# A change to a kernel

A Trainium2 kernel in Tile for eight cores. Each change is traced through the code before it is run; then its result is given, and at the end why.

## The inputs

From the reference program:

~~~python
D_MODEL = 1024
BATCH = 1
SEQ = 256
DEPTH = 2
N_META = 16
N_EVEN = (DEPTH + 1) // 2
N_ODD = DEPTH // 2
EPS = 1e-6
CONV_CH = D_MODEL // 2
CONV_WIDTH = 31
SB_HEADS = 8
SB_HEAD_DIM = 64
SB_WIDTH = SB_HEADS * SB_HEAD_DIM
Q_BLOCK = 128
EVEN_IN = 2 * CONV_CH + 3 * SB_WIDTH
EVEN_MIX = CONV_CH + SB_WIDTH
LRU_WIDTH = 1408
LRU_BLOCKS = 16
LRU_BLOCK_DIM = LRU_WIDTH // LRU_BLOCKS
LRU_CONV_WIDTH = 4
LRU_C = 8.0
D_FF = 2688
N_EXPERTS = 8
TOP_K = 2
D_FF_EXPERT = 3584
kernel_name = 'hybrid_conv_stickbreak_rglru_moe'
~~~

The reference program's inputs, by name, type and shape, before any split over the cores:

~~~text
x: bfloat16 [1, 256, 1024]
meta_tokens: bfloat16 [16, 1024]
mix_norm_even: bfloat16 [1, 1024]
w_in_even: bfloat16 [1, 1024, 2560]
conv_w: bfloat16 [1, 31, 512]
conv_b: bfloat16 [1, 512]
conv_ln_g: bfloat16 [1, 512]
conv_ln_b: bfloat16 [1, 512]
q_norm_g: bfloat16 [1, 64]
k_norm_g: bfloat16 [1, 64]
w_out_even: bfloat16 [1, 1024, 1024]
ffn_norm_even: bfloat16 [1, 1024]
ffn_w_gate: bfloat16 [1, 1024, 2688]
ffn_w_up: bfloat16 [1, 1024, 2688]
ffn_w_down: bfloat16 [1, 2688, 1024]
mix_norm_odd: bfloat16 [1, 1024]
w_in_odd: bfloat16 [1, 1024, 2816]
lru_conv_w: bfloat16 [1, 4, 1408]
lru_conv_b: bfloat16 [1, 1408]
gate_r_w: bfloat16 [1, 16, 88, 88]
gate_r_b: bfloat16 [1, 1408]
gate_i_w: bfloat16 [1, 16, 88, 88]
gate_i_b: bfloat16 [1, 1408]
lru_lambda: bfloat16 [1, 1408]
w_out_odd: bfloat16 [1, 1408, 1024]
ffn_norm_odd: bfloat16 [1, 1024]
router_w: bfloat16 [1, 1024, 8]
moe_w_gate: bfloat16 [1, 8, 1024, 3584]
moe_w_up: bfloat16 [1, 8, 1024, 3584]
moe_w_down: bfloat16 [1, 8, 3584, 1024]
~~~

## The kernel

This version passes the check below. Parts that the changes do not touch are left out, as marked.

~~~python
import numpy as np
import ml_dtypes
import concourse.bass as bass
from concourse import mybir
AF = mybir.ActivationFunctionType
ALU = mybir.AluOpType
# ... lines 7 to 12 stand in the diff
LNEXP = "natural_log_exp_and_others"
T = 272
NT = 34
CAP = 256
def input_shard_spec():
    return {
        "conv_w": (None, None, ALL),
        "conv_b": (None, ALL),
        "ffn_w_gate": (None, None, ALL),
        "ffn_w_up": (None, None, ALL),
        "ffn_w_down": (None, ALL, None),
# ... lines 24 to 35 left out
def _constants():
# ... lines 37 to 45 left out
    cols["iota"] = np.broadcast_to(np.arange(CAP)[None], (128, CAP)).astype(np.float32)
    cols["valid"] = ((p < NT) & ~((p < 16) & (np.arange(8)[None] == 0))).astype(np.float32)
# ... lines 48 to 50 left out
    for k, v in cols.items():
        off[k] = (o, v.shape[1])
        o += v.shape[1]
        arrays.append(v)
    return off, np.concatenate(arrays, axis=1).astype(ml_dtypes.bfloat16), np.eye(128).astype(ml_dtypes.bfloat16)
def kernel(tc, ins, outs):
    nc = tc.nc
    sy, ac, ve, po, pe = nc.sync, nc.scalar, nc.vector, nc.gpsimd, nc.tensor
    out = outs[0]
    pid = nc.partition_id()
    SYNC = mybir.DependencyInfo(mybir.DependencyClass.Sync, mybir.DependencyReason.DATA)
    off, carr, iarr = _constants()
    ctab = nc.inline_tensor(carr, name="ctab")
    itab = nc.inline_tensor(iarr, name="itab")
    def after(late, early):
        tc.add_manual_dep(late.ins, early.ins.name, SYNC, reason="pace")
    with (
        tc.sbuf_pool(name="cst", bufs=1) as cst,
        tc.sbuf_pool(name="big", bufs=1) as big,
        tc.psum_pool(name="ps", bufs=7) as psp,
        tc.psum_pool(name="pw", bufs=1) as pswarm,
        tc.manual_schedule(),
    ):
        def bank(dt=F32):
            return psp.tile([128, 512 if dt == F32 else 1024], dt, name="bank")
        MU, MD, R0 = 57344, 2 * 57344, 3 * 57344
        LAY = {
# ... lines 78 to 86 stand in the diff
                LAY[nm] = base
                base += (size + 31) // 32 * 32
            return base
        lay(R0, ("junk", 2048), ("sq", 544), ("rq", 1088), ("qh", 1088), ("zc", 1728), ("sp", 864), ("ww", 864),
# ... lines 91 to 101 stand in the diff
                if name in LAY:
                    return big.tile(shape, dt, name=name, offset=LAY[name])
                return cst.tile(shape, dt, name=name)
        act = wts = Arena()
        ident = cst.tile([128, 128], BF, name="ident")
        C = cst.tile([128, carr.shape[1]], BF, name="C")
        xt = act.tile([128, 3, 1024], BF, name="xt")
# ... lines 109 to 114 stand in the diff
        rwf = cst.tile([128, 8, 8], F32, name="rwf")
        def cc(name, rows=128, lo=0, n=None):
            o, w = off[name]
# ... lines 118 to 136 stand in the diff
                out=win[:, :, slot * 64:(slot + 1) * 64],
# ... lines 138 to 148 stand in the diff
            po.dma_start(out=vecB[r:r + n, 0:w_], in_=ins[nm][0].rearrange("(r c) -> r c", c=w_))
        po.dma_start(out=vecB[48:56, 0:88], in_=ins["lru_conv_w"][0].rearrange("j (b c) -> (j b) c", c=88))
        T_ = {}
        mgt, mut, mdt = [None] * 7, [None] * 7, [None] * 14
        def simple(nm, shape, view, src):
            def go():
                if nm not in T_:
                    T_[nm] = wts.tile(shape, BF, name=nm)
                return view(T_[nm]), src
            return go
        def gu(fc, kh, t):
            def go():
                lst, nm, o = ((mgt, "moe_w_gate", 0), (mut, "moe_w_up", MU))[t]
                if lst[fc] is None:
                    lst[fc] = big.tile([128, 8, 512], BF, name=f"{nm}{fc}", offset=o + fc * 8192)
                src = ins[nm][0, 0, kh * 512:(kh + 1) * 512, fc * 512:(fc + 1) * 512]
                return lst[fc][:, kh * 4:(kh + 1) * 4, :], src.rearrange("(k p) f -> p k f", p=128)
            return go
        def down(fp):
            def go():
                mdt[fp] = big.tile([128, 2, 1024], BF, name=f"md{fp}", offset=MD + fp * 4096)
                src = ins["moe_w_down"][0, 0, fp * 256:(fp + 1) * 256, :]
                return mdt[fp][:], src.rearrange("(f p) n -> p f n", p=128)
            return go
        wod, wid = ins["w_out_even"], ins["w_in_odd"]
        loads = []
        for h in range(2):
            for q in range(2):
                loads.append(simple("wo", [128, 8, 1024], lambda t, h=h, q=q: t[h * 64:(h + 1) * 64, q * 4:(q + 1) * 4, :],
                                    wod[0, h * 512 + q * 256:h * 512 + (q + 1) * 256, :].rearrange("(r p) n -> p r n", p=64)))
        for nm, inm in (("fg", "ffn_w_gate"), ("fu", "ffn_w_up")):
            loads.append(simple(nm, [128, 8, 336], lambda t: t[:], ins[inm][0].rearrange("(k p) f -> p k f", p=128)))
        loads.append(simple("fd", [112, 3, 1024], lambda t: t[:], ins["ffn_w_down"][0].rearrange("(k p) n -> p k n", p=112)))
        for h, base in ((1, 1408), (0, 0)):
            loads.append(simple("wio", [128, 8, 352], lambda t, h=h: t[:, :, h * 176:(h + 1) * 176],
                                wid[0, :, bass.ds(pid * 176 + base, 176)].rearrange("(k p) c -> p k c", p=128)))
        n_early = len(loads)
        loads.append(simple("woo", [88, 2, 1024], lambda t: t[:], ins["w_out_odd"][0].rearrange("(k p) n -> p k n", p=88)))
        loads.append(simple("gr", [88, 2, 88], lambda t: t[:], ins["gate_r_w"][0].rearrange("b i j -> i b j")))
        loads.append(simple("gi", [88, 2, 88], lambda t: t[:], ins["gate_i_w"][0].rearrange("b i j -> i b j")))
        loads.append(lambda: (rw[:], ins["router_w"][0].rearrange("(k p) e -> p k e", p=128)))
        loads += [gu(fc, kh, t) for fc in range(6) for kh in range(2) for t in range(2)]
        loads += [down(fp) for fp in (8, 9, 10, 11)]
        loads += [gu(6, kh, t) for kh in range(2) for t in range(2)]
        loads += [down(fp) for fp in (12, 13, 2, 3, 4, 5, 6, 7, 0, 1)]
        load_at = [0]
        def prefetch(n, dep):
            for i in range(n):
                if load_at[0] < len(loads):
                    o, src = loads[load_at[0]]()
                    load_at[0] += 1
                    d = sy.dma_start(out=o, in_=src)
                    if i == 0 and dep is not None:
                        after(d, dep)
        def exchange(dst, src, **pattern):
            shared = dict(shared_ins=[src], shared_outs=[dst]) if "reduce" in pattern else dict(shared_outs=[dst])
            with tc.collective(replica_groups=GROUPS, sems=1, **shared) as col:
                (recv,) = col.sems
                inc = col.remote_dma_broadcast_einops(dst, src, remote_sem=recv, **pattern)
                col.wait_inc(recv, inc, acquire=[dst])
# ... lines 209 to 216 stand in the diff
        c512 = cst.tile([64, 64], BF, name="c512")
        nones = cst.tile([128, 128], BF, name="nones")
# ... lines 219 to 228 stand in the diff
        junk2 = act.tile([128, 1024], BF, name="junk2")
        upad = act.tile([128, 304], BF, name="upad")
        vtok = act.tile([128, 3, 64], BF, name="vtok")
        xn = act.tile([128, 3, 1024], BF, name="xn")
        selw = act.tile([128, 528], BF, name="selw")
        sel = act.tile([128, 3, NT], BF, name="sel")
        ve.memset(ssq[:], 1.0)
        ve.memset(cd[:], 1.0 / 1024)
        ve.memset(c512[:], 1.0 / 512)
        ve.memset(nones[:], -1.0)
        ve.memset(upad[:], 0.0)
        ve.memset(vtok[:], 0.0)
        ve.memset(selw[:], 0.0)
# ... lines 242 to 256 stand in the diff
                o = i * T
                pe.transpose(b[:, o:o + 128], xn[:, 0, k * 128:(k + 1) * 128], idt())
                pe.transpose(b[:, o + 128:o + 256], xn[:, 1, k * 128:(k + 1) * 128], idt())
# ... lines 260 to 275 stand in the diff
        for k in range(8):
            pe.matmul(G2[:, 0:T], win[:, k, 128:256], xT[:, k, :], start=k == 0, stop=k == 7)
        sq = act.tile([128, T], BF, name="sq")
        ac.activation(sq[:], G1[:, 0:T], AF.Square)
        mq = bank()
        pe.matmul(mq[:, 0:T], cc("bd64"), sq[:], start=True, stop=True)
        vps = bank()
        for i, (o, n) in enumerate(((0, 128), (128, 128), (256, 16))):
            for k in range(8):
                pe.matmul(vps[0:n, i * 64:(i + 1) * 64], xT[:, k, o:o + n], win[:, k, 256:320], start=k == 0, stop=k == 7)
# ... lines 286 to 288 left out
        ve.tensor_scalar(out=sg[:], in0=G2[64:128, 0:T], scalar1=-40.0, scalar2=None, op0=ALU.max)
        ac.activation(sg[:], sg[:], AF.Exp, scale=-1.0)
        qh = act.tile([64, 2, T], BF, name="qh")
        ve.scalar_tensor_tensor(out=qh[:, 0, :], in0=G1[0:64, 0:T], scalar=gq8[:], in1=rq[0:64, :], op0=ALU.mult, op1=ALU.mult)
        ve.tensor_tensor(out=qh[:, 1, :], in0=G1[64:128, 0:T], in1=rq[64:128, :], op=ALU.mult)
        ac.activation(sg[:], sg[:], AF.Ln, bias=1.0)
        ac.activation(sg[:], sg[:], AF.Exp, scale=-1.0)
        zz = bank()
        W = 432
        pe.matmul(zz[:, 0:W], idt(), cc("mask"), start=True, stop=False, skip_group_check=True)
        pe.matmul(zz[:, 0:272], qh[:, 1, 0:128], qh[:, 0, :], start=False, stop=False, skip_group_check=True)
        pe.matmul(zz[:, 272:416], qh[:, 1, 128:256], qh[:, 0, 128:272], start=False, stop=False, skip_group_check=True)
        pe.matmul(zz[0:16, 416:432], qh[:, 1, 256:272], qh[:, 0, 256:272], start=False, stop=True, skip_group_check=True)
        zc = act.tile([128, W], F32, name="zc")
        sp = act.tile([128, W], BF, name="sp")
        ve.tensor_scalar(out=zc[:], in0=zz[:, 0:W], scalar1=40.0, scalar2=None, op0=ALU.min)
        ac.activation(zc[:], zc[:], AF.Exp)
        ac.activation(zc[:], zc[:], AF.Ln, bias=1.0)
        ve.tensor_tensor(out=upad[0:64, 30:30 + T], in0=G2[0:64, 0:T], in1=sg[:], op=ALU.mult)
        po.tensor_copy(out=upad[64:128, 29:29 + T], in_=upad[0:64, 30:30 + T])
        ve.tensor_copy(out=vtok[:, 0:2, :], in_=vps[:, 0:128].rearrange("p (s d) -> p s d", d=64))
        ve.tensor_copy(out=vtok[0:16, 2, :], in_=vps[0:16, 128:192])
        xo = bank()
        for m in range(8):
            for i, n in ((0, 128), (1, 128), (2, 16)):
# ... lines 314 to 331 stand in the diff
        pe.matmul(ops[64:128, 256:272], vtok[:, 2, :], ww[:, 416:432], start=False, stop=True, skip_group_check=True)
        vb = bank(BF)
        pe.transpose(vb[:, 0:64], vecB[:, :], idt(64, 64))
        ac.copy(mix[64:128, :], ops[64:128, 0:T])
# ... lines 336 to 341 stand in the diff
        warm(10)
        lm = bank()
        for r in range(8):
            pe.matmul(lm[0:64, 0:NT], c512[:], mixr[0:64, r, :], start=r == 0, stop=r == 7)
        warm(2)
        xc = act.tile([64, 8, NT], F32, name="xc")
        b1 = ve.tensor_tensor(out=xc[:], in0=mixr[0:64, :, :], in1=lm[0:64, 0:NT].unsqueeze(1).to_broadcast([64, 8, NT]), op=ALU.subtract)
        prefetch(3, b1)
        wo = T_["wo"]
        lsq = act.tile([64, 8, NT], BF, name="lsq")
        ac.activation(lsq[:], xc[:], AF.Square)
        lv = bank()
        for r in range(8):
            pe.matmul(lv[0:64, 0:NT], c512[:], lsq[:, r, :], start=r == 0, stop=r == 7)
        warm(6)
        ve.tensor_tensor(out=xc[:], in0=xc[:], in1=vTB[0:64, 24:32].unsqueeze(2).to_broadcast([64, 8, NT]), op=ALU.mult)
        lrs = act.tile([64, NT], F32, name="lrs")
        rsqrt_small(lrs[:], lv[0:64, 0:NT], lrs[:])
        ac.preload_act_table_set("silu_and_others")
        ve.tensor_tensor(out=xc[:], in0=xc[:], in1=lrs[:].unsqueeze(1).to_broadcast([64, 8, NT]), op=ALU.mult)
        ve.tensor_tensor(out=xc[:], in0=xc[:], in1=vTB[0:64, 32:40].unsqueeze(2).to_broadcast([64, 8, NT]), op=ALU.add)
        ac.activation(mixr[0:64, :, :], xc[:], AF.Silu)
        ac.preload_act_table_set(LNEXP)
        wps = bank()
# ... lines 366 to 369 left out
        ve.tensor_tensor(out=h1[:], in0=wps[:, 0:T].rearrange("p (m t) -> p m t", t=NT), in1=xown[:], op=ALU.add)
        def norm_stats(h, name):
            sq = act.tile([128, 8, NT], BF, name="sqn" + name)
            ac.activation(sq[:], h[:], AF.Square)
            st = bank()
            for m in range(8):
                pe.matmul(st[:, 0:NT], cd[:], sq[:, m, :], start=m == 0, stop=m == 7)
            rs = act.tile([128, NT], F32, name="rs" + name)
            rsqrt_small(rs[:], st[:, 0:NT], rs[:])
            return rs
        def norm(h, g0, name, dt=BF):
            hg = act.tile([128, 8, NT], F32, name="hg" + name)
            ve.tensor_tensor(out=hg[:], in0=h[:], in1=vTB[:, g0:g0 + 8].unsqueeze(2).to_broadcast([128, 8, NT]), op=ALU.mult)
            rs = norm_stats(h, name)
            hn = act.tile([128, 8, NT], dt, name="hn" + name)
            ve.tensor_tensor(out=hn[:], in0=hg[:], in1=rs[:].unsqueeze(1).to_broadcast([128, 8, NT]), op=ALU.mult)
            return hn
        def gather_all(hn, name):
            hall = act.tile([128, 8, 8, NT], BF, name="hall" + name)
# ... lines 389 to 405 stand in the diff
        po.memset(Pm[:], 0.0)
        fg, fu, fd = T_["fg"], T_["fu"], T_["fd"]
        hid = act.tile([112, 3, T], BF, name="hid")
        for f in range(3):
            gp, up = bank(), bank()
            for k in range(8):
                pe.matmul(gp[0:112, 0:T], fg[:, k, f * 112:(f + 1) * 112], hall1[:, :, k, :], start=k == 0, stop=k == 7)
            for k in range(8):
                pe.matmul(up[0:112, 0:T], fu[:, k, f * 112:(f + 1) * 112], hall1[:, :, k, :], start=k == 0, stop=k == 7)
            sl = act.tile([112, T], F32, name=f"sl{f}")
            b2 = ac.activation(sl[:], gp[0:112, 0:T], AF.Silu)
            if f == 0:
                prefetch(9, b2)
            ve.tensor_tensor(out=hid[:, f, :], in0=sl[:], in1=up[0:112, 0:T], op=ALU.mult)
        ac.preload_act_table_set(LNEXP)
        send1 = act.tile([128, 8, 8, NT], BF, name="send1")
        for m in range(8):
            dp = bank()
            for f in range(3):
                pe.matmul(dp[:, 0:T], fd[:, f, m * 128:(m + 1) * 128], hid[:, f, :], start=f == 0, stop=f == 2)
            srcv = dp[:, 0:T].rearrange("p (s t) -> p s t", t=NT)
            if m % 2 == 0:
                ve.tensor_copy(out=send1[:, :, m, :], in_=srcv)
            else:
                ac.copy(send1[:, :, m, :], srcv)
        warm(14)
        h2, b3 = reduce_to_owner(send1, h1, "2")
        prefetch(1, b3)
        hn2 = norm(h2, 8, "2")
        ac.preload_act_table_set("gelu_apprx_tanh_and_others")
        hall2 = gather_all(hn2, "2")
        warm(14)
        wio, woo, gr, gi = T_["wio"], T_["woo"], T_["gr"], T_["gi"]
        xpad = act.tile([88, 2, 3 + T], BF, name="xpad")
        po.memset(xpad[:], 0.0)
# ... lines 441 to 508 stand in the diff
            else:
                ac.copy(send2[:, :, m, :], srcv)
        warm(14)
        h3, b5 = reduce_to_owner(send2, h2, "3")
        prefetch(2, b5)
        hn3 = norm(h3, 16, "3", F32)
        hb3 = act.tile([128, 8, NT], BF, name="hb3")
        ac.copy(hb3[:], hn3[:])
        po.tensor_copy(out=rwf[:], in_=rw[:])
        lp = bank()
        for m in range(8):
            pe.matmul(lp[0:NT, 0:8], hn3[:, m, :], rwf[:, m, :], start=m == 0, stop=m == 7)
# ... lines 521 to 551 stand in the diff
        ve.tensor_tensor_scan(out=cin[:], data0=onz[:], data1=mk_[:], initial=0.0, op0=ALU.mult, op1=ALU.add)
        cex = act.tile([NT, 8], BF, name="cex")
        ve.tensor_tensor(out=cex[:], in0=cin[:], in1=mk_[:], op=ALU.subtract)
        pp = bank()
        pe.matmul(pp[0:NT, 0:8], cc("us", NT, 0, NT), mkb[:], start=True, stop=False)
        pe.matmul(pp[0:NT, 0:8], cc("ones34", NT, 0, NT), cex[:], start=False, stop=True)
        pt = bank()
        pe.matmul(pt[0:NT, 0:8], cc("ones34", NT, 0, NT), mkb[:], start=True, stop=True)
        pos = act.tile([NT, 8], F32, name="pos")
        ve.scalar_tensor_tensor(out=pos[:], in0=pp[0:NT, 0:8], scalar=1.0, in1=mk_[:], op0=ALU.add, op1=ALU.mult)
        ve.tensor_scalar(out=pos[:], in0=pos[:], scalar1=-1.0, scalar2=None, op0=ALU.add)
        cnt = act.tile([1, 4], F32, name="cnt")
        cni = act.tile([1, 4], I32, name="cni")
        ve.tensor_reduce(out=cnt[:, 0:1], in_=pt[0:1, 0:8], axis=mybir.AxisListType.X, op=ALU.add)
# ... lines 566 to 571 stand in the diff
        xcmp = act.tile([128, 8, CAP], BF, name="xcmp")
        po.memset(xcmp[:], 0.0)
        ytm = act.tile([128, 2, 1024], BF, name="ytm")
        def dyn(ap):
            return ap.shape_from_register(shr)
        MB = [bank() for _ in range(4)]
        for b_ in MB:
            ve.memset(b_[:, 0:CAP], 0.0)
        for m in range(8):
            gp = MB[m % 4]
            for r in range(8):
                pe.matmul(dyn(gp[:, 0:CAP]), htall[:, r, m * 128:(m + 1) * 128], dyn(Pm[:, r, :]), start=r == 0, stop=r == 7)
            if m % 2 == 0:
# ... lines 585 to 602 stand in the diff
                hidm.append(big.tile([128, 4, CAP], BF, name=f"hidm{fc}", offset=LAY["hidm0"] if fc == 0 else (fc - 1) * 8192))
            for k in range(8):
                pe.matmul(dyn(gp[:, 0:CAP]), mgt[fc][:, k, fo * 128:(fo + 1) * 128], dyn(xcmp[:, k, :]), start=k == 0, stop=k == 7)
            for k in range(8):
                pe.matmul(dyn(up[:, 0:CAP]), mut[fc][:, k, fo * 128:(fo + 1) * 128], dyn(xcmp[:, k, :]), start=k == 0, stop=k == 7)
            sl = act.tile([128, CAP], F32, name=f"sm{f % 2}")
# ... lines 609 to 615 stand in the diff
            for s in range(2):
                pe.transpose(yb[:, s * 128:(s + 1) * 128], yTs[m][:, s * 128:(s + 1) * 128], idt())
            ve.tensor_copy(out=ytm[:, :, m * 128:(m + 1) * 128], in_=yb[:, 0:256].rearrange("p (s d) -> p s d", s=2))
        def combine(m):
            op = bank()
            for s in range(2):
# ... lines 622 to 629 stand in the diff
                pe.matmul(dyn(yp[:, 0:CAP]), mdt[f // 2][:, f % 2, m * 128:(m + 1) * 128], dyn(hidm[f // 4][:, f % 4, :]), start=f == 0, stop=f == 27)
                if f == 8 and m >= 1:
                    scatter(m - 1)
                if f == 18 and m >= 1:
                    combine(m - 1)
                    if m == 4:
                        send_half(0)
            yTs[m] = act.tile([128, CAP], BF, name=f"yT{m % 2}")
# ... lines 638 to 647 stand in the diff
        otok = act.tile([NT, 1024], BF, name="otok")
        ve.tensor_copy(out=otok[:, 0:512], in_=tb[0:NT, 0:512])
        ac.copy(otok[:, 512:1024], tb[0:NT, 512:1024])
        otall = act.tile([NT, 8, 1024], BF, name="otall")
        exchange(otall[:], otok[:], repeat="R p f -> S p R f")
        sy.dma_start(out=out[0, 18:256, :].rearrange("(r j) d -> j r d", j=NT), in_=otall[:, 1:8, :])
        ac.dma_start(out=out[0, 0:18, :], in_=otall[16:34, 0, :])
~~~

## The check

Each version is built for the chip and then run in the instruction-level simulator with its race detector on. The run must end, and the outputs must be finite and agree with the reference within bounds. A version can fail by a data race, a semaphore race, a deadlock, NaN or inf, wrong values, a read of memory that it has not written, or a refusal by the build. The simulator fills memory that was never written with NaN and refuses most reads of bytes that still belong to an earlier tile. Tile gives a tile its slot at its first write; tiles of one tag take their slots in the order in which the code first writes them, while other ready work may be reordered; a deadlock over slots is found when the kernel is built. The race detector takes semaphore waits and drains, with what follows from them, as order. Queue order serves between TensorE's matmuls and transposes, except in the row-tile case below; on another engine it does not order a compute instruction's write after an earlier compute instruction's read, whatever the distance. It also counts as data races, when nothing orders them, two engines on one PSUM bank and 32-partition quadrant, reads included; two matmuls from different row tiles of one tiling mode into one bank and quadrant; and two Pool instructions in which different Q7 cores both read or both write the same 16 partitions, the cores being counted from each operand's start partition. A wait on an engine's compute instruction covers its earlier compute instructions. Most reads of SBUF or PSUM bytes last written under another tensor's name are refused, padding included.

## Change 1, to the kernel above

~~~diff
--- before.py
+++ after.py
@@ -7,6 +7,7 @@
 BF = mybir.dt.bfloat16
 F32 = mybir.dt.float32
 I32 = mybir.dt.int32
+U16 = mybir.dt.uint16
 EPS = 1e-6
 GROUPS = [list(range(8))]
 ALL = ("core_a", "core_b", "hbm")
@@ -78,9 +79,9 @@
             "wo": MD, "xt": MD + 16384, "win": MD + 22528, "xT": MD + 27648,
             "fg": MD + 32768, "fu": MD + 38144, "fd": MD + 43520, "wio": MD + 49664, "xn": MD + 49664,
             "woo": 49152, "junk2": 53248, "gg": 106496, "tr": 108672, "ti": 110848,
-            "htall": MD + 16384, "Pm": MD, "PG": MD + 4096,
-            "send3a": MU, "send3b": MU + 2176, "rs4a": MU + 4352, "rs4b": MU + 4896, "otok": MU + 5440,
-            "of": MU + 7488, "otall": MU + 8192,
+            "htall": MD + 16128, "Pm": MD, "PG": MD + 4096,
+            "send3a": MU, "send3b": MU + 2176, "rv4a": MU + 4352, "rv4b": MU + 6528, "otok": MU + 8704,
+            "of": MU + 10752, "otall": MU + 16384,
         }
         def lay(base, *items):
             for nm, size in items:
@@ -91,11 +92,13 @@
             ("upad", 608), ("mix", 544), ("vtok", 384), ("dw", 2048), ("sg", 1088), ("selw", 1056), ("sel", 204),
             ("mixr", 544), ("xown", 1088))
         lay(R0, ("xc", 1088), ("lsq", 544), ("lrs", 136))
+        for i in ("1", "2", "3"):
+            LAY["hg" + i], LAY["sqn" + i] = 55296, 56384
         for i in ("1", "2"):
             lay(R0, ("hall" + i, 4352), ("send" + i, 4352))
-        lay(R0 + 8704, ("hid", 1632), ("sl0", 1088), ("sl1", 1088), ("sl2", 1088))
-        lay(R0 + 8704, ("xpad", 1100), ("dl", 1408), ("xcv", 1088), ("aa", 2176), ("e2", 2176), ("yl", 1088))
-        lay(R0, ("htok", 2048), ("xcmp", 4096), ("GT", 1088), ("sm0", 1024), ("sm1", 1024), ("ytm", 4096), ("yT0", 512),
+        lay(R0 + 8704, ("hid", 1632), ("sl0", 1088), ("sl1", 1088), ("sl2", 1088), ("recv2", 4352))
+        lay(R0 + 8704, ("xpad", 1100), ("dl", 1408), ("xcv", 1088), ("aa", 2176), ("e2", 2176), ("yl", 1088), ("recv3", 4352))
+        lay(R0, ("htok", 2080), ("xcmp", 4096), ("GT", 1088), ("sm0", 1024), ("sm1", 1024), ("ytm", 4096), ("yT0", 512),
             ("yT1", 512), ("hidm0", 2048))
         class Arena:
             def tile(self, shape, dt, name):
@@ -109,6 +112,7 @@
         win = wts.tile([128, 8, 320], BF, name="win")
         vecA = cst.tile([32, 128], BF, name="vecA")
         vecB = cst.tile([64, 128], BF, name="vecB")
+        vTG = cst.tile([128, 8], F32, name="vTG")
         vTA = cst.tile([128, 32], F32, name="vTA")
         vTB = cst.tile([128, 64], F32, name="vTB")
         rw = cst.tile([128, 8, 8], BF, name="rw")
@@ -118,19 +122,20 @@
             return C[0:rows, o + lo:o + (w if n is None else lo + n)]
         def idt(rows=128, n=128):
             return ident[0:rows, 0:n]
-        po.memset(vecA[:], 0.0)
-        po.memset(vecB[:], 0.0)
+        vecG = cst.tile([8, 128], BF, name="vecG")
+        wrm = cst.tile([128, 512], BF, name="wrm")
+        EPSB = cst.tile([128, 1], F32, name="EPSB")
+        ve.memset(wrm[:], 0.0)
+        ve.memset(EPSB[:], EPS)
+        ve.memset(vecA[:], 0.0)
+        ve.memset(vecB[:], 0.0)
+        ac.dma_start(out=xt[:, 1, :], in_=ins["x"][0, 112:240, :])
+        sy.dma_start(out=xt[16:128, 0, :], in_=ins["x"][0, 0:112, :])
+        ac.preload_act_table_set(LNEXP)
         sy.dma_start(out=xt[0:16, 0, :], in_=ins["meta_tokens"][:, :])
-        sy.dma_start(out=xt[16:128, 0, :], in_=ins["x"][0, 0:112, :])
-        ac.dma_start(out=xt[:, 1, :], in_=ins["x"][0, 112:240, :])
         sy.dma_start(out=xt[0:16, 2, :], in_=ins["x"][0, 240:256, :])
-        ac.dma_start(out=ident[:], in_=itab[:, :])
-        po.dma_start(out=vecA[0:8, :], in_=ins["mix_norm_even"][0].rearrange("(r c) -> r c", c=128))
-        po.dma_start(out=vecA[8:23, :], in_=ins["conv_w"][0, 0:30, :].rearrange("(i j) c -> i (j c)", j=2))
-        po.dma_start(out=vecA[23:24, 0:64], in_=ins["conv_w"][0, 30:31, :])
-        po.dma_start(out=vecA[24:25, 0:64], in_=ins["conv_b"][:, :])
-        po.dma_start(out=vecA[25:26, 0:64], in_=ins["q_norm_g"][:, :])
-        po.dma_start(out=vecA[26:27, 0:64], in_=ins["k_norm_g"][:, :])
+        po.dma_start(out=ident[:], in_=itab[:, :])
+        po.dma_start(out=vecG[:], in_=ins["mix_norm_even"][0].rearrange("(r c) -> r c", c=128))
         wi = ins["w_in_even"]
         def load_win(eng, slot, base):
             eng.dma_start(
@@ -138,11 +143,16 @@
                 in_=wi[0, :, bass.ds(pid * 64 + base, 64)].rearrange("(k p) c -> p k c", p=128),
             )
         load_win(sy, 0, 1024)
-        load_win(ac, 1, 1536)
+        load_win(sy, 1, 1536)
         load_win(sy, 2, 0)
-        load_win(ac, 3, 512)
-        ac.dma_start(out=C[:], in_=ctab[:, :])
+        load_win(sy, 3, 512)
+        sy.dma_start(out=C[:], in_=ctab[:, :])
         load_win(sy, 4, 2048)
+        po.dma_start(out=vecA[0:15, :], in_=ins["conv_w"][0, 0:30, :].rearrange("(i j) c -> i (j c)", j=2))
+        po.dma_start(out=vecA[15:16, 0:64], in_=ins["conv_w"][0, 30:31, :])
+        po.dma_start(out=vecA[16:17, 0:64], in_=ins["conv_b"][:, :])
+        po.dma_start(out=vecA[17:18, 0:64], in_=ins["q_norm_g"][:, :])
+        po.dma_start(out=vecA[18:19, 0:64], in_=ins["k_norm_g"][:, :])
         for r, nm, w_, n in ((0, "ffn_norm_even", 128, 8), (8, "mix_norm_odd", 128, 8), (16, "ffn_norm_odd", 128, 8),
                              (24, "conv_ln_g", 64, 8), (32, "conv_ln_b", 64, 8), (40, "lru_conv_b", 88, 2),
                              (42, "gate_r_b", 88, 2), (44, "gate_i_b", 88, 2), (46, "lru_lambda", 88, 2)):
@@ -209,8 +219,6 @@
         def rsqrt_small(dst, src_ps, tmp):
             ac.activation(tmp, src_ps, AF.Ln, bias=EPSB[0:tmp.shape[0], :])
             ac.activation(dst, tmp, AF.Exp, scale=-0.5)
-        EPSB = cst.tile([128, 1], F32, name="EPSB")
-        wrm = cst.tile([128, 512], BF, name="wrm")
         wps_ = pswarm.tile([128, 512], F32, name="wps_")
         ones = cst.tile([128, 128], BF, name="ones")
         cd = cst.tile([128, 128], BF, name="cd")
@@ -219,10 +227,7 @@
         def warm(n):
             for _ in range(n):
                 pe.matmul(wps_[:], wrm[:, 0:128], wrm[:], start=True, stop=True, skip_group_check=True)
-        ve.memset(EPSB[:], EPS)
-        ve.memset(wrm[:], 0.0)
-        ac.preload_act_table_set(LNEXP)
-        warm(8)
+        warm(15)
         ssq = act.tile([128, 3], F32, name="ssq")
         rst = act.tile([128, 3], F32, name="rst")
         junk = act.tile([128, 1024], BF, name="junk")
@@ -242,15 +247,15 @@
         xT = act.tile([128, 8, T], BF, name="xT")
         ac.activation(junk[:], xt[:, 0, :], AF.Square, accum_out=ssq[:, 0:1])
         ve.scalar_tensor_tensor(out=junk2[:], in0=xt[:, 1, :], scalar=1.0, in1=xt[:, 1, :], op0=ALU.mult, op1=ALU.mult, accum_out=ssq[:, 1:2])
-        ac.activation(junk[0:16, :], xt[0:16, 2, :], AF.Square, accum_out=ssq[0:16, 2:3])
+        ve.scalar_tensor_tensor(out=junk2[0:16, :], in0=xt[0:16, 2, :], scalar=1.0, in1=xt[0:16, 2, :], op0=ALU.mult, op1=ALU.mult, accum_out=ssq[0:16, 2:3])
         ac.activation(rst[:], ssq[:], AF.Ln, scale=1.0 / 1024, bias=EPSB[:])
         ac.activation(rst[:], rst[:], AF.Exp, scale=-0.5)
         ve.tensor_copy(out=selw[:, 256:384], in_=ident[:])
         vb = bank(BF)
-        pe.transpose(vb[:, 0:32], vecA[:, :], idt(32, 32))
+        pe.transpose(vb[:, 0:8], vecG[:, :], idt(8, 8))
+        ve.tensor_copy(out=vTG[:], in_=vb[:, 0:8])
         for i, n in ((0, 128), (1, 128), (2, 16)):
             ve.tensor_scalar(out=xn[0:n, i, :], in0=xt[0:n, i, :], scalar1=rst[0:n, i:i + 1], scalar2=None, op0=ALU.mult)
-        ve.tensor_copy(out=vTA[:], in_=vb[:, 0:32])
         for g, ks in enumerate(((0, 1, 2), (3, 4, 5), (6, 7))):
             b = bank(BF)
             for i, k in enumerate(ks):
@@ -260,16 +265,19 @@
                 pe.transpose(b[:, o + 256:o + 272], xn[0:16, 2, k * 128:(k + 1) * 128], idt(16, 16))
             for i, k in enumerate(ks):
                 if k % 2 == 0:
-                    ac.activation(xT[:, k, :], b[:, i * T:(i + 1) * T], AF.Copy, scale=vTA[:, k:k + 1])
+                    ac.activation(xT[:, k, :], b[:, i * T:(i + 1) * T], AF.Copy, scale=vTG[:, k:k + 1])
                 else:
-                    ve.tensor_scalar(out=xT[:, k, :], in0=b[:, i * T:(i + 1) * T], scalar1=vTA[:, k:k + 1], scalar2=None, op0=ALU.mult)
+                    ve.tensor_scalar(out=xT[:, k, :], in0=b[:, i * T:(i + 1) * T], scalar1=vTG[:, k:k + 1], scalar2=None, op0=ALU.mult)
+        vb = bank(BF)
+        pe.transpose(vb[:, 0:32], vecA[:, :], idt(32, 32))
+        ve.tensor_copy(out=vTA[:], in_=vb[:, 0:32])
         dw = wts.tile([128, 16, 64], BF, name="dw")
         po.tensor_tensor(out=dw[:], in0=cc("id2").unsqueeze(1).to_broadcast([128, 16, 64]),
-                         in1=vTA[:, 8:24].unsqueeze(2).to_broadcast([128, 16, 64]), op=ALU.mult)
+                         in1=vTA[:, 0:16].unsqueeze(2).to_broadcast([128, 16, 64]), op=ALU.mult)
         for i in range(3):
             po.tensor_copy(out=sel[:, i, :], in_=selw[:, bass.ds(pid * NT + 256 - 128 * i, NT)])
         gq8 = cst.tile([64, 1], F32, name="gq8")
-        po.tensor_scalar(out=gq8[:], in0=vTA[0:64, 25:26], scalar1=vTA[0:64, 26:27], scalar2=0.125, op0=ALU.mult, op1=ALU.mult)
+        po.tensor_scalar(out=gq8[:], in0=vTA[0:64, 17:18], scalar1=vTA[0:64, 18:19], scalar2=0.125, op0=ALU.mult, op1=ALU.mult)
         G1, G2 = bank(), bank()
         for k in range(8):
             pe.matmul(G1[:, 0:T], win[:, k, 0:128], xT[:, k, :], start=k == 0, stop=k == 7)
@@ -314,18 +322,21 @@
                 pe.matmul(xo[:, m * NT:(m + 1) * NT], xt[0:n, i, m * 128:(m + 1) * 128], sel[0:n, i, :], start=i == 0, stop=i == 2)
         ve.tensor_tensor(out=sp[:], in0=zc[:], in1=zz[:, 0:W], op=ALU.max)
         cps = bank()
-        for i in range(16):
-            pe.matmul(cps[0:64, 0:T], dw[:, i, :], upad[:, 2 * i:2 * i + T], start=i == 0, stop=i == 15)
+        def conv(lo, hi):
+            for i in range(lo, hi):
+                pe.matmul(cps[0:64, 0:T], dw[:, i, :], upad[:, 2 * i:2 * i + T], start=i == 0, stop=i == 15)
+        conv(0, 6)
         pe.matmul(zz[:, 0:272], cc("nu"), sp[:, 0:272], start=False, stop=False, skip_group_check=True)
         pe.matmul(zz[:, 128:272], nones[:], sp[:, 272:416], start=False, stop=False, skip_group_check=True)
         pe.matmul(zz[:, 256:272], nones[:], sp[:, 416:432], start=False, stop=False, skip_group_check=True)
         pe.matmul(zz[:, 272:416], cc("nu"), sp[:, 272:416], start=False, stop=False, skip_group_check=True)
         pe.matmul(zz[:, 400:416], nones[:], sp[:, 416:432], start=False, stop=False, skip_group_check=True)
         pe.matmul(zz[:, 416:432], cc("nu"), sp[:, 416:432], start=False, stop=True, skip_group_check=True)
+        conv(6, 16)
         ww = act.tile([128, W], BF, name="ww")
         ac.activation(ww[:], zz[:, 0:W], AF.Exp)
         mix = act.tile([128, T], BF, name="mix")
-        ve.tensor_scalar(out=mix[0:64, :], in0=cps[0:64, 0:T], scalar1=vTA[0:64, 24:25], scalar2=None, op0=ALU.add)
+        ve.tensor_scalar(out=mix[0:64, :], in0=cps[0:64, 0:T], scalar1=vTA[0:64, 16:17], scalar2=None, op0=ALU.add)
         ops = bank()
         pe.matmul(ops[64:128, 0:T], vtok[:, 0, :], ww[:, 0:272], start=True, stop=False, skip_group_check=True)
         pe.matmul(ops[64:128, 128:272], vtok[:, 1, :], ww[:, 272:416], start=False, stop=False, skip_group_check=True)
@@ -336,6 +347,16 @@
         xown = act.tile([128, 8, NT], F32, name="xown")
         ve.tensor_copy(out=xown[:], in_=xo[:, 0:T].rearrange("p (m t) -> p m t", t=NT))
         ve.tensor_copy(out=vTB[:], in_=vb[:, 0:64])
+        lam = cst.tile([88, 8], F32, name="lam")
+        hb = cst.tile([88, 4], F32, name="hb")
+        ve.tensor_scalar(out=lam[:, 0:2], in0=vTB[0:88, 46:48], scalar1=-1.0, scalar2=None, op0=ALU.mult)
+        ve.tensor_scalar(out=lam[:, 2:4], in0=lam[:, 0:2], scalar1=40.0, scalar2=None, op0=ALU.min)
+        ac.activation(lam[:, 2:4], lam[:, 2:4], AF.Exp)
+        ac.activation(lam[:, 2:4], lam[:, 2:4], AF.Ln, bias=1.0)
+        ve.tensor_tensor(out=lam[:, 2:4], in0=lam[:, 2:4], in1=lam[:, 0:2], op=ALU.max)
+        ve.tensor_scalar(out=lam[:, 4:6], in0=lam[:, 2:4], scalar1=-4.0, scalar2=None, op0=ALU.mult)
+        ve.tensor_scalar(out=lam[:, 6:8], in0=lam[:, 2:4], scalar1=-8.0, scalar2=None, op0=ALU.mult)
+        ve.tensor_scalar(out=hb[:], in0=vTB[0:88, 42:46], scalar1=0.5, scalar2=None, op0=ALU.mult)
         mixr = act.tile([128, 8, NT], BF, name="mixr")
         prefetch(6, None)
         exchange(mixr[:], mix[:].rearrange("p (s t) -> p s t", t=NT), rearrange="R p S t -> S p R t")
@@ -389,17 +410,20 @@
             exchange(hall[:].rearrange("p r m t -> p r (m t)"), hn[:].rearrange("p m t -> p (m t)"), repeat="R p f -> S p R f")
             return hall
         def reduce_to_owner(send, h, name):
-            recv = act.tile([128, T], BF, name="rs" + name + "_")
-            exchange(recv[:], send[:].rearrange("p s m t -> p s (m t)"), reduce="R p S f -> S p f", op=ALU.add)
+            recv = act.tile([128, 8, T], BF, name="recv" + name)
+            exchange(recv[:], send[:].rearrange("p s m t -> p s (m t)"), rearrange="R p S f -> S p R f")
+            sm = bank()
+            for r in range(8):
+                pe.matmul(sm[:, 0:T], idt(), recv[:, r, :], start=r == 0, stop=r == 7)
             hn = act.tile([128, 8, NT], F32, name="h" + name)
-            ins_ = ve.tensor_tensor(out=hn[:], in0=recv[:].rearrange("p (m t) -> p m t", t=NT), in1=h[:], op=ALU.add)
+            ins_ = ve.tensor_tensor(out=hn[:], in0=sm[:, 0:T].rearrange("p (m t) -> p m t", t=NT), in1=h[:], op=ALU.add)
             return hn, ins_
         warm(4)
         hn1 = norm(h1, 0, "1")
         ac.preload_act_table_set("silu_and_others")
         hall1 = gather_all(hn1, "1")
         warm(12)
-        htall = act.tile([128, 8, 1024], BF, name="htall")
+        htall = act.tile([128, 8, 1040], BF, name="htall")
         Pm = act.tile([128, 8, CAP], BF, name="Pm")
         for r in range(8):
             po.memset(htall[:, r, :], 0.0)
@@ -441,68 +465,73 @@
         dl = wts.tile([88, 8, 88], BF, name="dl")
         for i in range(8):
             po.tensor_scalar(out=dl[:, i, :], in0=idt(88, 88), scalar1=vTB[0:88, 48 + i:49 + i], scalar2=None, op0=ALU.mult)
-        lam = cst.tile([88, 8], F32, name="lam")
-        po.tensor_scalar(out=lam[:, 0:2], in0=vTB[0:88, 46:48], scalar1=-1.0, scalar2=None, op0=ALU.mult)
-        po.tensor_scalar(out=lam[:, 2:4], in0=lam[:, 0:2], scalar1=40.0, scalar2=None, op0=ALU.min)
-        hb = cst.tile([88, 4], F32, name="hb")
-        po.tensor_scalar(out=hb[:], in0=vTB[0:88, 42:46], scalar1=0.5, scalar2=None, op0=ALU.mult)
-        for b in range(2):
+        def xproj(b):
             xp = bank()
             for k in range(8):
                 pe.matmul(xp[0:88, 0:T], wio[:, k, 176 + b * 88:264 + b * 88], hall2[:, :, k, :], start=k == 0, stop=k == 7)
             if b == 0:
                 b4 = ac.copy(xpad[:, b, 3:3 + T], xp[0:88, 0:T])
-                prefetch(8, b4)
+                prefetch(7, b4)
             else:
                 ve.tensor_copy(out=xpad[:, b, 3:3 + T], in_=xp[0:88, 0:T])
-        gps = []
-        for b in range(2):
-            g_ = bank()
-            for k in range(8):
-                pe.matmul(g_[0:88, 0:T], wio[:, k, b * 88:88 + b * 88], hall2[:, :, k, :], start=k == 0, stop=k == 7)
-            gps.append(g_)
         xcv = act.tile([88, 2, T], BF, name="xcv")
-        for b in range(2):
+        gg = act.tile([88, 2, T], F32, name="gg")
+        tr = act.tile([88, 2, T], F32, name="tr")
+        ti = act.tile([88, 2, T], F32, name="ti")
+        aa = act.tile([88, 2, T], F32, name="aa")
+        e2 = act.tile([88, 2, T], F32, name="e2")
+        def conv4(b):
             cp = bank()
             for j in range(4):
                 pe.matmul(cp[0:88, 0:T], dl[:, 2 * j + b, :], xpad[:, b, j:j + T], start=j == 0, stop=j == 3)
             ve.tensor_scalar(out=xcv[:, b, :], in0=cp[0:88, 0:T], scalar1=vTB[0:88, 40 + b:41 + b], scalar2=None, op0=ALU.add)
-        gg = act.tile([88, 2, T], F32, name="gg")
-        for b in range(2):
-            ac.activation(gg[:, b, :], gps[b][0:88, 0:T], AF.Gelu_apprx_tanh)
-        tr = act.tile([88, 2, T], F32, name="tr")
-        ti = act.tile([88, 2, T], F32, name="ti")
-        for w_, t_, o in ((gr, tr, 0), (gi, ti, 2)):
-            for b in range(2):
+        def gproj(b):
+            g_ = bank()
+            for k in range(8):
+                pe.matmul(g_[0:88, 0:T], wio[:, k, b * 88:88 + b * 88], hall2[:, :, k, :], start=k == 0, stop=k == 7)
+            return g_
+        def gates(b):
+            for w_, t_, o in ((gr, tr, 0), (gi, ti, 2)):
                 rp = bank()
                 pe.matmul(rp[0:88, 0:T], w_[:, b, :], xcv[:, b, :], start=True, stop=True)
                 ac.activation(t_[:, b, :], rp[0:88, 0:T], AF.Tanh, scale=0.5, bias=hb[:, o + b:o + b + 1])
+        xproj(0)
+        xproj(1)
+        conv4(0)
+        g0 = gproj(0)
+        gates(0)
+        ac.activation(gg[:, 0, :], g0[0:88, 0:T], AF.Gelu_apprx_tanh)
+        conv4(1)
+        g1 = gproj(1)
+        ac.activation(gg[:, 1, :], g1[0:88, 0:T], AF.Gelu_apprx_tanh)
+        gates(1)
         ac.preload_act_table_set(LNEXP)
-        ac.activation(lam[:, 2:4], lam[:, 2:4], AF.Exp)
-        ac.activation(lam[:, 2:4], lam[:, 2:4], AF.Ln, bias=1.0)
-        ve.tensor_tensor(out=lam[:, 2:4], in0=lam[:, 2:4], in1=lam[:, 0:2], op=ALU.max)
-        po.tensor_scalar(out=lam[:, 4:6], in0=lam[:, 2:4], scalar1=-4.0, scalar2=None, op0=ALU.mult)
-        po.tensor_scalar(out=lam[:, 6:8], in0=lam[:, 2:4], scalar1=-8.0, scalar2=None, op0=ALU.mult)
-        aa = act.tile([88, 2, T], F32, name="aa")
-        e2 = act.tile([88, 2, T], F32, name="e2")
         for b in range(2):
             ac.activation(e2[:, b, :], tr[:, b, :], AF.Exp, scale=lam[:, 6 + b:7 + b], bias=lam[:, 6 + b:7 + b])
-        ve.scalar_tensor_tensor(out=ti[:], in0=ti[:], scalar=1.0, in1=xcv[:], op0=ALU.add, op1=ALU.mult)
-        ve.tensor_scalar(out=e2[:], in0=e2[:], scalar1=0.99999994, scalar2=None, op0=ALU.min)
+            ve.scalar_tensor_tensor(out=ti[:, b, :], in0=ti[:, b, :], scalar=1.0, in1=xcv[:, b, :], op0=ALU.add, op1=ALU.mult)
+            ve.tensor_scalar(out=e2[:, b, :], in0=e2[:, b, :], scalar1=0.99999994, scalar2=None, op0=ALU.min)
         for b in range(2):
+            ac.activation(e2[:, b, :], e2[:, b, :], AF.Ln, scale=-1.0, bias=1.0)
+            ac.activation(e2[:, b, :], e2[:, b, :], AF.Exp, scale=0.5)
             ac.activation(aa[:, b, :], tr[:, b, :], AF.Exp, scale=lam[:, 4 + b:5 + b], bias=lam[:, 4 + b:5 + b])
-        ac.activation(e2[:], e2[:], AF.Ln, scale=-1.0, bias=1.0)
-        ac.activation(e2[:], e2[:], AF.Exp, scale=0.5)
-        ve.tensor_tensor(out=ti[:], in0=ti[:], in1=e2[:], op=ALU.mult)
         yl = act.tile([88, 2, T], BF, name="yl")
+        send2 = act.tile([128, 8, 8, NT], BF, name="send2")
+        dps = [bank() for _ in range(6)]
+        warm(10)
         for b in range(2):
+            ve.tensor_tensor(out=ti[:, b, :], in0=ti[:, b, :], in1=e2[:, b, :], op=ALU.mult)
             ve.tensor_tensor_scan(out=aa[:, b, :], data0=aa[:, b, :], data1=ti[:, b, :], initial=0.0, op0=ALU.mult, op1=ALU.add)
             ve.scalar_tensor_tensor(out=yl[:, b, :], in0=aa[:, b, :], scalar=0.5, in1=gg[:, b, :], op0=ALU.mult, op1=ALU.mult)
-        send2 = act.tile([128, 8, 8, NT], BF, name="send2")
-        for m in range(8):
-            dp = bank()
-            for b in range(2):
-                pe.matmul(dp[:, 0:T], woo[:, b, m * 128:(m + 1) * 128], yl[:, b, :], start=b == 0, stop=b == 1)
+            if b == 0:
+                for m in range(6):
+                    pe.matmul(dps[m][:, 0:T], woo[:, 0, m * 128:(m + 1) * 128], yl[:, 0, :], start=True, stop=False)
+        for m in range(8):
+            if m < 6:
+                dp = dps[m]
+            else:
+                dp = bank()
+                pe.matmul(dp[:, 0:T], woo[:, 0, m * 128:(m + 1) * 128], yl[:, 0, :], start=True, stop=False)
+            pe.matmul(dp[:, 0:T], woo[:, 1, m * 128:(m + 1) * 128], yl[:, 1, :], start=False, stop=True)
             srcv = dp[:, 0:T].rearrange("p (s t) -> p s t", t=NT)
             if m % 2 == 0:
                 ve.tensor_copy(out=send2[:, :, m, :], in_=srcv)
@@ -521,31 +550,32 @@
         tb = bank(BF)
         for m in range(8):
             pe.transpose(tb[0:NT, m * 128:(m + 1) * 128], hb3[:, m, :], idt())
-        htok = act.tile([NT, 1024], BF, name="htok")
+        htok = act.tile([NT, 1040], BF, name="htok")
+        ve.tensor_copy(out=htok[:, 1024:1040].bitcast(F32), in_=lp[0:NT, 0:8])
         ve.tensor_copy(out=htok[:, 0:512], in_=tb[0:NT, 0:512])
         ac.copy(htok[:, 512:1024], tb[0:NT, 512:1024])
-        exchange(htall[0:NT, :, :], htok[:], repeat="R p f -> S p R f")
-        lg = act.tile([NT, 8], F32, name="lg")
-        ve.tensor_copy(out=lg[:], in_=lp[0:NT, 0:8])
-        mx = act.tile([NT, 8], F32, name="mx")
-        ve.max(out=mx[:], in_=lg[:])
-        nm = act.tile([NT, 4], F32, name="nm")
-        ve.tensor_scalar(out=nm[:, 0:1], in0=mx[:, 0:1], scalar1=-1.0, scalar2=None, op0=ALU.mult)
-        ex = act.tile([NT, 8], F32, name="ex")
-        ac.activation(ex[:], lg[:], AF.Exp, bias=nm[:, 0:1])
-        sel = act.tile([NT, 8], F32, name="sel")
-        ve.tensor_scalar(out=sel[:], in0=lg[:], scalar1=mx[:, 1:2], scalar2=None, op0=ALU.is_ge)
-        ve.scalar_tensor_tensor(out=ex[:], in0=ex[:], scalar=1.0, in1=sel[:], op0=ALU.mult, op1=ALU.mult, accum_out=nm[:, 1:2])
-        ve.reciprocal(nm[:, 2:3], nm[:, 1:2])
-        ve.tensor_scalar(out=ex[:], in0=ex[:], scalar1=nm[:, 2:3], scalar2=None, op0=ALU.mult)
+        exchange(htall[0:NT, :, :].bitcast(U16), htok[:].bitcast(U16), repeat="R p f -> S p R f")
+        lgo = act.tile([NT, 8], F32, name="lgo")
+        l2 = act.tile([NT, 8, 8], F32, name="l2")
+        m12 = act.tile([NT, 4, 8], F32, name="m12")
+        dd = act.tile([NT, 2, 8], F32, name="dd")
         ge = act.tile([128, 8], F32, name="ge")
-        exchange(ge[0:NT, :], ex[:], rearrange="R p S -> S p R")
-        ac.preload_act_table_set("silu_and_others")
-        ac.preload_act_table_set("silu_and_others")
         mk_ = act.tile([NT, 8], F32, name="mk_")
         mkb = act.tile([NT, 8], BF, name="mkb")
-        ve.scalar_tensor_tensor(out=mk_[:], in0=ge[0:NT, :], scalar=0.0, in1=cc("valid", NT), op0=ALU.is_gt, op1=ALU.mult)
+        lgv = htall[0:NT, :, 1024:1040].bitcast(F32)
+        b6 = ve.tensor_reduce(out=m12[:, 0, :], in_=lgv, axis=mybir.AxisListType.X, op=ALU.max)
+        ve.tensor_tensor(out=l2[:], in0=lgv, in1=m12[:, 0, :].unsqueeze(2).to_broadcast([NT, 8, 8]), op=ALU.is_ge)
+        ve.tensor_copy(out=lgo[:].unsqueeze(2), in_=lgv[:, :, bass.ds(pid, 1)])
+        ve.scalar_tensor_tensor(out=l2[:], in0=l2[:], scalar=-1e30, in1=lgv, op0=ALU.mult, op1=ALU.add)
+        ve.tensor_tensor(out=dd[:, 0, :], in0=lgo[:], in1=m12[:, 0, :], op=ALU.subtract)
+        ve.tensor_reduce(out=m12[:, 1, :], in_=l2[:], axis=mybir.AxisListType.X, op=ALU.max)
+        ve.tensor_tensor(out=mk_[:], in0=lgo[:], in1=m12[:, 1, :], op=ALU.is_ge)
+        ve.tensor_tensor(out=mk_[:], in0=mk_[:], in1=cc("valid", NT), op=ALU.mult)
         ve.tensor_copy(out=mkb[:], in_=mk_[:])
+        ve.tensor_tensor(out=dd[:, 1, :], in0=m12[:, 1, :], in1=m12[:, 0, :], op=ALU.subtract)
+        prefetch(len(loads) - load_at[0] - 7, b6)
+        ac.activation(dd[:], dd[:], AF.Exp)
+        ac.preload_act_table_set("silu_and_others")
         cin = act.tile([NT, 8], F32, name="cin")
         onz = act.tile([NT, 8], F32, name="onz")
         po.memset(onz[:], 1.0)
@@ -566,6 +596,9 @@
         ve.tensor_scalar(out=cni[:, 0:1], in0=cnt[:, 0:1], scalar1=2.0, scalar2=None, op0=ALU.max)
         for r in range(8):
             ve.tensor_scalar(out=Pm[0:NT, r, :], in0=cc("iota", NT), scalar1=pos[:, r:r + 1], scalar2=None, op0=ALU.is_equal)
+        ve.tensor_scalar(out=dd[:, 1, :], in0=dd[:, 1, :], scalar1=1.0, scalar2=None, op0=ALU.add)
+        ve.reciprocal(dd[:, 1, :], dd[:, 1, :])
+        ve.tensor_tensor(out=ge[0:NT, :], in0=dd[:, 0, :], in1=dd[:, 1, :], op=ALU.mult)
         nreg = pe.value_load(cni[0:1, 0:1], min_val=2, max_val=CAP)
         shr = pe.shape_register(0)
         pe.move_shape([shr], [[(1, nreg)]])
@@ -585,18 +618,21 @@
                 ve.tensor_copy(out=xcmp[:, m, :], in_=gp[:, 0:CAP])
             else:
                 ac.copy(xcmp[:, m, :], gp[:, 0:CAP])
-        PG = act.tile([NT, 8, CAP], BF, name="PG")
-        for r in range(8):
-            ve.tensor_scalar(out=PG[:, r, :], in0=Pm[0:NT, r, :], scalar1=ge[0:NT, r:r + 1], scalar2=None, op0=ALU.mult)
-        GT = act.tile([128, 2, 8, NT], BF, name="GT")
-        for s in range(2):
-            gb = bank(BF)
-            for r in range(8):
-                pe.transpose(gb[:, r * NT:(r + 1) * NT], PG[:, r, s * 128:(s + 1) * 128], idt(NT, NT))
-            ac.copy(GT[:, s, :, :], gb[:, 0:T].rearrange("p (r t) -> p r t", t=NT))
-        prefetch(100, None)
+        prefetch(5, None)
         hidm = []
+        GT = None
         for f in range(28):
+            if f == 6:
+                PG = act.tile([NT, 8, CAP], BF, name="PG")
+                for r in range(8):
+                    ve.tensor_scalar(out=PG[:, r, :], in0=Pm[0:NT, r, :], scalar1=ge[0:NT, r:r + 1], scalar2=None, op0=ALU.mult)
+                GT = act.tile([128, 2, 8, NT], BF, name="GT")
+                for s in range(2):
+                    gb = bank(BF)
+                    for r in range(8):
+                        pe.transpose(gb[:, r * NT:(r + 1) * NT], PG[:, r, s * 128:(s + 1) * 128], idt(NT, NT))
+                    ac.copy(GT[:, s, :, :], gb[:, 0:T].rearrange("p (r t) -> p r t", t=NT))
+                prefetch(100, None)
             gp, up = MB[f % 2 * 2], MB[f % 2 * 2 + 1]
             fc, fo = divmod(f, 4)
             if fo == 0:
@@ -609,7 +645,7 @@
             ac.activation(sl[:], gp[:, 0:CAP], AF.Silu)
             ve.tensor_tensor(out=hidm[fc][:, fo, :], in0=sl[:], in1=up[:, 0:CAP], op=ALU.mult)
         send3 = [act.tile([128, 8, 4, NT], BF, name="send3" + x) for x in "ab"]
-        rs4 = [act.tile([128, 4, NT], BF, name="rs4" + x) for x in "ab"]
+        rv4 = [act.tile([128, 8, 4 * NT], BF, name="rv4" + x) for x in "ab"]
         yTs = [None] * 8
         def scatter(m):
             yb = bank(BF)
@@ -622,8 +658,12 @@
                 pe.matmul(op[:, 0:T], ytm[:, s, m * 128:(m + 1) * 128], GT[:, s, :, :], start=s == 0, stop=s == 1)
             ac.copy(send3[m // 4][:, :, m % 4, :], op[:, 0:T].rearrange("p (s t) -> p s t", t=NT))
         def send_half(h):
-            exchange(rs4[h][:].rearrange("p m t -> p (m t)"), send3[h][:].rearrange("p s m t -> p s (m t)"),
-                     reduce="R p S f -> S p f", op=ALU.add)
+            exchange(rv4[h][:], send3[h][:].rearrange("p s m t -> p s (m t)"), rearrange="R p S f -> S p R f")
+        sm = bank()
+        def sum_half(h):
+            n = 4 * NT
+            for r in range(8):
+                pe.matmul(sm[:, h * n:(h + 1) * n], idt(), rv4[h][:, r, :], start=r == 0, stop=r == 7, skip_group_check=True)
         for m in range(8):
             yp = MB[m % 4]
             for f in range(28):
@@ -638,10 +678,12 @@
             ac.copy(yTs[m][:], yp[:, 0:CAP])
         scatter(7)
         combine(7)
+        sum_half(0)
         send_half(1)
+        sum_half(1)
         of = act.tile([128, 8, NT], BF, name="of")
         for h in range(2):
-            ve.tensor_tensor(out=of[:, h * 4:(h + 1) * 4, :], in0=rs4[h][:], in1=h3[:, h * 4:(h + 1) * 4, :], op=ALU.add)
+            ve.tensor_tensor(out=of[:, h * 4:(h + 1) * 4, :], in0=sm[:, h * 4 * NT:(h + 1) * 4 * NT].rearrange("p (m t) -> p m t", t=NT), in1=h3[:, h * 4:(h + 1) * 4, :], op=ALU.add)
         tb = bank(BF)
         for m in range(8):
             pe.transpose(tb[0:NT, m * 128:(m + 1) * 128], of[:, m, :], idt())
~~~

### Trace

1. The diff, hunk by hunk.
 - U16 alias.
 - LAY: htall moves to MD+16128; rv4a/rv4b replace rs4a/rs4b; otok, of and otall move; hg and sqn get fixed offsets; recv2 and recv3 are added; htok is 2080 bytes.
 - vTG and vecG are split from vTA and vecA; memsets go to Vector; load queues change.
 - EPSB, wrm and the table preload move up; the third square moves to Vector.
 - vTA's transpose moves later and its columns shift by 8.
 - conv is split around the zz matmuls; lam and hb are computed earlier.
 - `reduce_to_owner` gathers eight blocks and sums them by identity matmuls.
 - The recurrent block is reordered, with six open banks `dps`.
 - Logits travel inside htok; the gate is recomputed on every core.
 - PG and GT move to f == 6; prefetch counts change.
 - The final halves use rv4 and `sum_half`.

2. LAY near MD. htall is [128, 8, 1040] bf16, 16640 bytes, from MD+16128 to MD+32768, exactly where fg and `md8` begin. Does it cut into wo, which ends at MD+16384? It does, by 256 bytes, but wo's readers are the wps matmuls before h1. htall's first write is `po.memset(htall[:, r, :], 0.0)`, after `gather_all(hn1, "1")`, so the bytes pass on in order. Pm is MD to +4096, PG to +8192.

3. LAY elsewhere. hg is 1088 bytes, 55296 to 56384; sqn is 544, to 56928, below MU = 57344; junk2 ends at 55296. At MU: send3a 0–2176, send3b to 4352, rv4a (8·136·2 = 2176) to 6528, rv4b to 8704, otok 2048 to 10752, of to at most 11840, otall 16384–32768. None of these overlap one another.
 recv2 starts at R0+8704+1632+3·1088 = R0+13600 and ends at R0+17952. It covers mixr and xown (last read at h1) and later aa, e2 and yl, which are written after h2 is formed. recv3 starts at R0+17760 and ends at R0+22112, byte 194144. The cst total cannot be formed, but hg, sqn and the two rs receive tiles leave it, more than enters.

4. vecA. `vecA[0:15]` takes 30 rows of 64 as 15 rows of 128; row 15 takes conv row 30, its upper half zero by the memset. Rows 16, 17 and 18 hold bias, q gain and k gain. Readers: dw uses `vTA[:, 0:16]`, gq8 uses 17 and 18, the mix bias uses 16. These agree. vecG's 8 rows are fully written by one DMA, and `idt(8, 8)` matches. Lines 286 to 288 and 366 to 369 are left out, so a vTA column there cannot be checked.

5. Prologue. wrm and EPSB are written before warm(15) and before the Ln. ssq is set to 1.0 ahead of the accumulators, so its column 2 is defined for rows 16 and up. The second junk2 write covers a tile already written by Vector, and the tracker sees the overlap. ident arrives by the Pool queue and its readers wait on it.

6. conv split. cps gets start at i = 0 and stop at i = 15; zz lies in another bank. Can zz's matmuls disturb cps? A `first_mm` clear reaches only its own bank, and the zz ones have `start=False`. Seven slots serve G1, G2, mq, vps, zz, xo and cps; ops then takes one of theirs, whose readers come earlier. No cycle forms.

7. lam and hb move before the mixr exchange. vTB is copied just before. Exp and Ln run under LNEXP, preloaded at the start; Silu's preload follows later. Column ranges 0:2, 2:4, 4:6 and 6:8 are all written before the e2 and aa activations.

8. reduce_to_owner. The source is [p, S, 272], the destination [p, R, 272], pattern "R p S f -> S p R f"; mixr uses the same form. Every r of recv is written by some core, and the matmuls follow `acquire=[dst]`. The sum keeps f as (m t), which the add rearranges. The add has one PSUM and one SBUF input, legal for Vector. Is the send tile reused too soon? xcmp now spans R0+2080 to 6176 and overlaps send2 at R0+4352; `po.memset(xcmp[:], 0.0)` is a tracked write after the transfer's read.

9. Recurrent block. xproj(0), xproj(1), conv4(0), gproj(0), two rp and so on each take a bank and have a reader already in the code. For dps: at b = 0, m = 0..5 takes six slots with start and no stop. Then m = 0 closes dps[0] and evacuates it. m = 6 takes the seventh slot; m = 7 needs dps[0]'s slot, already copied to send2. No wait depends on a later write, so no slot deadlock. Each group owns its bank, so no bits are cleared across groups; every m ends with b = 1 and stop. warm uses the other pool.

10. Data order there. For b = 0, ti·e2, the scan and yl[:, 0] come before the first woo matmul; b = 1 likewise. e2 is Exp, min, then Ln and Exp, all per b. Tanh and Gelu stay under the gelu set until `ac.preload_act_table_set(LNEXP)`.

11. Prefetch. There are 55 loads: 9 early, 4 small, 24 gu, 4 down, 4 gu6, 10 down. Counts: 6, 3, 9, 1, 7, 2 give 28. At b6: 55−28−7 = 20, reaching 48, the last being fp 2. Does fp 2 (MD+8192 to 12288) hit live data? Pm and PG end at 8192 and htall begins at 16128, so it is free. gu6 covers 49152–57344 (woo, hg3, sqn3) and MU+49152 (gg, tr, ti), all read by then. prefetch(5) loads fp 3 to 7; fp 3 ends at 16384 and overlaps htall, but it follows the MB loop that reads htall. The last two, fp 0 and 1, cover Pm and PG and come after GT's transposes at f == 6. That order holds for the first, middle and last load.

12. Logits. htok[:, 1024:1040] as F32 is 8 values at byte 2048, aligned; columns 0:1024 are filled by the two copies. The exchange runs as U16, so no bit pattern is interpreted. htall's row pitch is 2080 bytes, 520 F32, so `lgv` starts 4-byte aligned with legal steps. `lgv[:, :, bass.ds(pid, 1)]` picks this core's expert for each source rank; the result is [34, 8, 1], matching `lgo[:].unsqueeze(2)`. pid now feeds Vector, where before it fed DMA queues and Pool; the printed lines show no limit.

13. Gate values. m1 is the maximum, l2 drops it by −1e30, m2 is the second. mk is lgo ≥ m2 times valid. The weight is exp(lgo−m1)/(1+exp(m2−m1)), the top-2 softmax. Unselected entries of ge are finite, and their Pm rows are zero because pos is −1. The Exp precedes the silu preload, and both halves of dd are written. Values agree with the former gate.

14. f == 6. GT is assigned before combine first reads it. MB holds four slots and the two gb take free ones. Pm is still intact there, since fp 0 has not been queued.

15. The tail. sm is first written in sum_half(0), after combine(7). Half 1's start clears the bank's bits, not data, as the Trainium skill's PSUM page states, so half 0's finished sum stays. `of` reads sm after both halves in the code. Six live banks at most. rv4 rows are all written by the eight cores, over mut[0], whose readers have ended locally; `shared_outs=[dst]` gates peers.

16. Weighing. No printed line yields a fault. The riskiest access is the F32 view of htall's last 16 columns; it is closed by the htok copy of lp before the exchange and by the acquire on htall. Left-out lines and the register slice on Vector remain as small doubt. The forecast is a pass.

Verdict before the run: it passes the check (chance of passing: 76 in 100).

### Result

The version passed the check.

## Why change 1 passed

A near version deadlocked:

~~~text
concourse.bass_interp.DeadlockException: Deadlock detected!
Tile md0_1072 (needed by I-1073, InstDMACopy from kernel.py::209) is waiting for a slot of tag 'offset=114688 bytes=4096 bufs=1 align_bytes=32' of pool 'big' (bufs=1); all of that tag's slots are held by Pm_577.
If the tiles on a line above must be live at the same time, raise bufs= for their tag or give some of them another tag.
If tiles on the same bytes must be live at the same time, give one of them other bytes, for example with offset= or a larger ring window.
Core 0, ins I-1075, InstDMACopy from kernel.py::209 deadlocked waiting for instruction I-1073, InstDMACopy from kernel.py::209 to start in instruction I-1075
[cut]
~~~

From that version to this one:

~~~diff
--- before.py
+++ after.py
@@ -8,4 +8,5 @@
 F32 = mybir.dt.float32
 I32 = mybir.dt.int32
+U16 = mybir.dt.uint16
 EPS = 1e-6
 GROUPS = [list(range(8))]
@@ -554,5 +555,5 @@
         ve.tensor_copy(out=htok[:, 0:512], in_=tb[0:NT, 0:512])
         ac.copy(htok[:, 512:1024], tb[0:NT, 512:1024])
-        exchange(htall[0:NT, :, :], htok[:], repeat="R p f -> S p R f")
+        exchange(htall[0:NT, :, :].bitcast(U16), htok[:].bitcast(U16), repeat="R p f -> S p R f")
         lgo = act.tile([NT, 8], F32, name="lgo")
         l2 = act.tile([NT, 8, 8], F32, name="l2")
@@ -573,5 +574,5 @@
         ve.tensor_copy(out=mkb[:], in_=mk_[:])
         ve.tensor_tensor(out=dd[:, 1, :], in0=m12[:, 1, :], in1=m12[:, 0, :], op=ALU.subtract)
-        prefetch(100, b6)
+        prefetch(len(loads) - load_at[0] - 7, b6)
         ac.activation(dd[:], dd[:], AF.Exp)
         ac.preload_act_table_set("silu_and_others")
@@ -618,4 +619,5 @@
             else:
                 ac.copy(xcmp[:, m, :], gp[:, 0:CAP])
+        prefetch(5, None)
         hidm = []
         GT = None
@@ -631,4 +633,5 @@
                         pe.transpose(gb[:, r * NT:(r + 1) * NT], PG[:, r, s * 128:(s + 1) * 128], idt(NT, NT))
                     ac.copy(GT[:, s, :, :], gb[:, 0:T].rearrange("p (r t) -> p r t", t=NT))
+                prefetch(100, None)
             gp, up = MB[f % 2 * 2], MB[f % 2 * 2 + 1]
             fc, fo = divmod(f, 4)
~~~

The easiest place to break is the weight prefetch. `down(0)` and `down(1)` land on MD to MD+8192, the bytes of `Pm` and `PG`, and `down(3)` to `down(7)` reach into `htall`, which starts at MD+16128.

The list holds 55 loads. Earlier calls take 6+3+9+1+7+2 = 28, so `prefetch(len(loads) - load_at[0] - 7, b6)` takes 20 and stops after fp 2, on free bytes. `prefetch(5, None)` follows the matmuls that read `htall`. `prefetch(100, None)` takes fp 0 and 1 at `f == 6`, after the multiplies into `PG`, the last readers of `Pm`, and after GT's transposes, the last readers of `PG`.

The near version had `prefetch(100, b6)`, queueing all seven before those readers. The message says `md0_1072` waits for offset 114688 (= MD), held by `Pm_577`, whose readers come later in the code. The last line printed shows I-1075, a copy from the same code line, waiting for I-1073 to start. The message as printed does not name the rest of the cycle, but the code supplies one: `Pm`'s last readers write `PG`, `PG` has the same offset and size as `md1`, which that version writes first, and `md1` is queued on Sync behind `md0`. Whether fp 3 to 7 would also have stuck on `htall` is not named.

The rule, from the message: a tile at fixed bytes gets its slot only when the earlier tile there is released. The kernel before the change kept it with `prefetch(100, None)` after GT. Separately, the near version lacked the U16 views; what they alone change is not run.

On a chip. No chip run of this version is shown, and a pass in the simulator leaves that open.

The trace in hindsight. The forecast was right. Step 11 decided it: it counted 28 loads, 20 more, then five, then two, and placed each after its last reader.

Step 15 is false in "over mut[0]": `rv4b` spans MU+6528 to MU+8704, so its last 512 bytes lie in `mut[1]`, which starts at MU+8192. Both tiles' readers end before.

Step 2 rests on the wps matmuls, which stand in left-out lines; step 4 says its own gap. The pass settles, for the checker only, the doubt over the `pid` slice on Vector in step 12 and over the columns in step 4.

To carry over. When prefetches that land on fixed offsets are moved earlier, count the load list up to each call and check that every load's bytes have had their last reader earlier in the code.
